# A change to a kernel

A Trainium2 kernel in Tile for eight cores. Each change is traced through the code before it is run; then its result is given, and at the end why.

## The inputs

From the reference program:

~~~python
D_MODEL = 2048
BATCH = 1
SEQ = 256
DEPTH = 2
N_META = 16
ATTN_HEADS = 16
ATTN_HEAD_DIM = 64
ATTN_WIDTH = ATTN_HEADS * ATTN_HEAD_DIM
Q_BLOCK = 128
CONV_WIDTH = D_MODEL - ATTN_WIDTH
CONV_K = 3
PROJ_WIDTH = 3 * ATTN_WIDTH + ATTN_HEADS + 3 * CONV_WIDTH
S5_GROUP = 16
S5_GROUPS = D_MODEL // S5_GROUP
S5_STATE = 64
S5_MIN_DECAY = 1e-4
S5_DT_MIN = 1e-3
S5_DT_MAX = 1e-1
FFN_HIDDEN = int(math.ceil(8 * D_MODEL / 3 / 256) * 256)
NORM_EPS = 1e-6
N_EVEN = (DEPTH + 1) // 2
N_ODD = DEPTH // 2
kernel_name = "fox_shortconv_s5_hybrid_trunk"
~~~

The reference program's inputs, by name, type and shape, before any split over the cores:

~~~text
x: bfloat16 [1, 256, 2048]
meta_tokens: bfloat16 [16, 2048]
norm_g: bfloat16 [2, 4, 2048]
ab_w_in: bfloat16 [1, 2048, 6160]
ab_b_f: bfloat16 [1, 16]
ab_conv_w: bfloat16 [1, 3, 1024]
ab_conv_b: bfloat16 [1, 1024]
ab_w_o: bfloat16 [1, 2048, 2048]
s5_a_re: bfloat16 [1, 128, 64]
s5_a_im: bfloat16 [1, 128, 64]
s5_log_step: bfloat16 [1, 128]
s5_b_re: bfloat16 [1, 128, 64, 16]
s5_b_im: bfloat16 [1, 128, 64, 16]
s5_c_re: bfloat16 [1, 128, 16, 64]
s5_c_im: bfloat16 [1, 128, 16, 64]
s5_d: bfloat16 [1, 2048]
s5_w_glu1: bfloat16 [1, 2048, 2048]
s5_w_glu2: bfloat16 [1, 2048, 2048]
ffn_w_gate: bfloat16 [2, 2048, 5632]
ffn_w_up: bfloat16 [2, 2048, 5632]
ffn_w_down: bfloat16 [2, 5632, 2048]
~~~

## The kernel

This version passes the check below. Parts that the changes do not touch are left out, as marked.

~~~python
import numpy as np
from concourse import mybir, bass
from concourse.masks import make_identity
AF = mybir.ActivationFunctionType
ALU = mybir.AluOpType
AX = mybir.AxisListType
BF = mybir.dt.bfloat16
F32 = mybir.dt.float32
AXES = ("core_a", "core_b", "hbm")
L = 272
LR = 256
NCH = 34
# ... lines 13 to 50 left out
def kernel(tc, ins, outs):
    nc = tc.nc
    V, S, P, T, SY = nc.vector, nc.scalar, nc.gpsimd, nc.tensor, nc.sync
    GROUP = [list(range(8))]
    out = outs[0]
    def tt(eng, o, a, b, op):
        return eng.tensor_tensor(out=o, in0=a, in1=b, op=op)
    def mul(eng, o, a, b):
        return tt(eng, o, a, b, ALU.mult)
    def add(eng, o, a, b):
        return tt(eng, o, a, b, ALU.add)
    def sub(eng, o, a, b):
        return tt(eng, o, a, b, ALU.subtract)
    def ts(eng, o, a, s1, op0, s2=None, op1=None):
        if op1 is None:
            return eng.tensor_scalar(out=o, in0=a, scalar1=s1, scalar2=None, op0=op0)
        return eng.tensor_scalar(out=o, in0=a, scalar1=s1, scalar2=s2, op0=op0, op1=op1)
    def stt(o, a, s, b, op0, op1):
        return V.scalar_tensor_tensor(out=o, in0=a, scalar=s, in1=b, op0=op0, op1=op1)
    def act(o, a, f, **kw):
        return S.activation(out=o, in_=a, func=f, **kw)
    import contextlib
    stack = contextlib.ExitStack()
    with stack:
        cp = stack.enter_context(tc.sbuf_pool(name="const", bufs=1))
# ... lines 76 to 78 left out
        ap_ = stack.enter_context(tc.sbuf_pool(name="acts", bufs=1))
        def big(tag, name, shape, dt=BF):
            return ap_.tile(shape, dt, name=name, tag="big" + tag, bufs=1)
        def f2(name, shape=None, dt=F32):
            return ap_.tile(shape or [128, 2, L], dt, name=name, tag="f2", bufs=5)
        def f1(name, shape=None, dt=F32):
            return ap_.tile(shape or [128, L], dt, name=name, tag="f1", bufs=13)
        def hb(name, shape=None, dt=BF):
            return ap_.tile(shape or [128, L], dt, name=name, tag="hb", bufs=8)
        def c1(name, shape, dt=F32):
            return ap_.tile(shape, dt, name=name, tag="c1", bufs=6)
# ... lines 90 to 92 left out
        def msc(name, dt=F32):
            return pp.tile([128, 512 if dt == F32 else 1024], dt, name=name, tag="ms", bufs=2)
        stack.enter_context(tc.manual_schedule())
        wj = cp.tile([128, 512], BF, name="wj")
        def warm(n):
            ps = msc("warm")
            for _ in range(n):
                T.matmul(ps[:, :], lhsT=wj[:, 0:128], rhs=wj[:, :], start=True, stop=True)
        V.memset(wj[:], 0.0)
        pid = nc.partition_id()
        chain = []
        SYNC = mybir.DependencyInfo(mybir.DependencyClass.Sync, mybir.DependencyReason.DATA)
        def ld(out, in_, w=3):
            i = SY.dma_start(out=out, in_=in_)
            if len(chain) >= w:
# ... lines 108 to 114 stand in the diff
        junk = xj[:, 1, :]
        x = ins["x"][0]
        glt = cp.tile([128, 128], BF, name="glt")
        SY.dma_start(out=xt[2][0:16, :], in_=x[240:256, :])
        SY.dma_start(out=xt[0][0:16, :], in_=ins["meta_tokens"][:, :])
        SY.dma_start(out=xt[0][16:128, :], in_=x[0:112, :])
        SY.dma_start(out=glt[:], in_=ins["norm_g"].rearrange("l n (k p) -> (l n k) p", p=128))
        SY.dma_start(out=xt[1][:, :], in_=x[112:240, :])
# ... lines 123 to 130 left out
        nvec = cst[:, 266:308]
        wi = ins["ab_w_in"][0].rearrange("(k p) c -> p k c", p=128)
        wfg = cp.tile([128, 16, 2], BF, name="wfg")
        w8 = [dp.tile([128, 16, 256], BF, name=f"win{i}", offset=8192 * i) for i in range(3)]
        colb = {"q": 0, "k": 1024, "v": 2048, "gc": 3072 + 16 + 1024, "xc": 3072 + 16 + 2048, "gb": 3072 + 16}
        slot = {"q": (0, 0), "k": (0, 1), "v": (1, 0), "gc": (1, 1), "xc": (2, 0), "gb": (2, 1)}
# ... lines 137 to 144 stand in the diff
        SY.dma_start(out=s5ab[0:8, :], in_=ins["s5_a_re"][0].rearrange("(q r) p -> q (r p)", r=2))
        SY.dma_start(out=s5ab[8:16, :], in_=ins["s5_a_im"][0].rearrange("(q r) p -> q (r p)", r=2))
        lsb = cp.tile([128, 8], BF, name="lsb")
        lsv = ins["s5_log_step"].rearrange("o (q r) -> r o q", r=2)
        for r in range(2):
            SY.dma_start(out=lsb[64 * r:64 * r + 64, :], in_=lsv[r].broadcast_to([64, 8]))
        load_in("k")
        SY.dma_start(out=cst[:], in_=ctab[:, :])
        for n in ("v", "gc", "xc"):
            load_in(n)
        cwc = cp.tile([128, 4], BF, name="cwc")
# ... lines 156 to 161 stand in the diff
            ld(out=wo[:, 4 * h:4 * h + 4], in_=wov[:, 4 * h:4 * h + 4])
        bw = cp.tile([128, 2, 8, 16], BF, name="bw")
        for ri, n in enumerate(("s5_b_re", "s5_b_im")):
            bv = ins[n][0].rearrange("(q r) p h -> r p q h", r=2)
            for r in range(2):
                SY.dma_start(out=bw[64 * r:64 * r + 64, ri], in_=bv[r])
        cw_in = cp.tile([128, 2, 2, 64], BF, name="cw_in")
        for ri, n in enumerate(("s5_c_re", "s5_c_im")):
            SY.dma_start(out=cw_in[:, ri], in_=ins[n][0].rearrange("(t g) h p -> (g h) t p", t=2))
        dcol = cp.tile([128, 2], BF, name="dcol")
        SY.dma_start(out=dcol[:], in_=ins["s5_d"][0].rearrange("(t p) -> p t", p=128))
        g13b = cp.tile([128, 256], BF, name="g13b")
        def load_ffn(l):
            wgu = wp.tile([128, 16, 1408], BF, name=f"wgu{l}", tag="wgu")
            gv = ins["ffn_w_gate"][l].rearrange("(k p) c -> p k c", p=128)
# ... lines 177 to 192 left out
        wgu0, wd0 = load_ffn(0)
        ld(out=selst[:], in_=etab[:, :, :])
        identb = cp.tile([128, 128], BF, name="identb")
        make_identity(nc, identb[:])
        identf = cp.tile([128, 128], F32, name="identf")
        P.tensor_copy(out=identf[:], in_=identb[:])
        onesf = cp.tile([128, 128], F32, name="onesf")
# ... lines 200 to 217 left out
        MAGIC = 12582912.0
        P1, P2 = 6.28125, 0.0019350051879882812
        P3 = float(2 * np.pi - P1 - P2)
        def s5_a():
            abp = msc("abp", BF)
            T.transpose(abp[:, 0:16], s5ab[:], identb[0:16, 0:16])
            ab = cp.tile([128, 2, 8], F32, name="ab")
            S.copy(out=ab[:].rearrange("p a b -> p (a b)"), in_=abp[:, 0:16])
            lam = t8("lam")
            ts(P, lam[:], ab[:, 0], -1e-4, ALU.min)
            dl = t8("dl")
            act(dl[:], lsb[:], AF.Exp)
            x1, ang = t8("x1"), t8("ang")
            mul(P, x1[:], lam[:], dl[:])
            mul(P, ang[:], ab[:, 1], dl[:])
            em, po, mk, xs, kq, rg = [t8(n) for n in ("em", "po", "mk", "xs", "kq", "rg")]
            act(em[:], x1[:], AF.Exp)
            ts(P, kq[:], ang[:], float(1.0 / (2 * np.pi)), ALU.mult)
            ts(P, kq[:], kq[:], MAGIC, ALU.add)
            ts(P, kq[:], kq[:], -MAGIC, ALU.add)
            for c in (P1, P2, P3):
                ts(P, rg[:], kq[:], -c, ALU.mult)
                add(P, ang[:], ang[:], rg[:])
            ts(P, ang[:], ang[:], 3.1415925, ALU.min, -3.1415925, ALU.max)
# ... lines 242 to 247 stand in the diff
            for d in (7, 6, 5, 4, 3, 2):
                mul(P, po[:], po[:], xs[:])
                ts(P, po[:], po[:], 1.0 / d, ALU.mult, 1.0, ALU.add)
            mul(P, po[:], po[:], xs[:])
            ts(P, mk[:], x1[:], -0.35, ALU.is_ge)
# ... lines 253 to 270 stand in the diff
            act(tab[:, 1], at[:], AF.Sin)
            act(sh[:], at[:, 1], AF.Sin, scale=0.5)
            act(at[:], at[:], AF.Abs)
            act(tab[:, 0], at[:], AF.Sin, scale=-1.0, bias=hpi[:])
            S.preload_act_table_set(LNEXP)
            return ab, lam, em, mn, tab, sh
        def s5_small(ab, lam, em, mn, tab, sh):
            pw = cp.tile([128, 2, 9, 8], F32, name="pw")
            for r in range(2):
                mul(V, pw[:, r], mn[:], tab[:, r, 0:9])
            cm1, nr, den, t1, cr, ci, dn2 = [t8(n) for n in ("cm1", "nr", "den", "t1", "cr", "ci", "dn2")]
            ni = pw[:, 1, 1]
            stt(cm1[:], sh[:], -2.0, sh[:], ALU.mult, ALU.mult)
            mul(V, nr[:], em[:], tab[:, 0, 1])
            mul(V, den[:], lam[:], lam[:])
            mul(V, t1[:], ab[:, 1], ab[:, 1])
            add(V, nr[:], nr[:], cm1[:])
            add(V, den[:], den[:], t1[:])
            mul(V, cr[:], nr[:], lam[:])
            mul(V, t1[:], ni, ab[:, 1])
            V.reciprocal(out=dn2[:], in_=den[:])
            mul(V, ci[:], ni, lam[:])
            add(V, cr[:], cr[:], t1[:])
            mul(V, t1[:], nr[:], ab[:, 1])
            mul(V, cr[:], cr[:], dn2[:])
            sub(V, ci[:], ci[:], t1[:])
            mul(V, ci[:], ci[:], dn2[:])
            bb = cp.tile([128, 2, 8, 16], F32, name="bb")
            tb = cp.tile([128, 2, 8, 16], F32, name="tb")
            crb = cr[:].unsqueeze(2).to_broadcast([128, 8, 16])
            cib = ci[:].unsqueeze(2).to_broadcast([128, 8, 16])
            mul(V, bb[:, 0], bw[:, 0], crb)
            mul(V, tb[:, 0], bw[:, 1], cib)
            mul(V, bb[:, 1], bw[:, 1], crb)
            sub(V, bb[:, 0], bb[:, 0], tb[:, 0])
            mul(V, tb[:, 1], bw[:, 0], cib)
            add(V, bb[:, 1], bb[:, 1], tb[:, 1])
            MD = cp.tile([128, 2, 8, 33], F32, name="MD")
            V.tensor_copy(out=MD[:], in_=mn[:, 8].unsqueeze(1).unsqueeze(3).to_broadcast([128, 2, 8, 33]))
            V.memset(MD[:, :, :, 0:1], 0.0)
            CT = cp.tile([128, 2, 8, 16], F32, name="CT")
            cps = msc("cps", BF)
            for ri in range(2):
                for tt_ in range(2):
                    T.transpose(cps[0:64, (ri * 2 + tt_) * 128:(ri * 2 + tt_ + 1) * 128], cw_in[:, ri, tt_, :], identb[:])
            cpv = cps[0:64, 0:512].rearrange("p (a q r h) -> p a q r h", a=2, q=8, r=2)
            for r in range(2):
                for ri in range(2):
                    S.copy(out=CT[64 * r:64 * r + 64, ri], in_=cpv[:, ri, :, r, :])
            RT = [tab[:, r, 9:42, :].rearrange("p c q -> p q c") for r in range(2)]
            return bb, pw, CT, RT, MD
# ... lines 322 to 326 left out
        rcx = cp.tile([128, 3], F32, name="rcx")
        act(rcx[:], ssx[:], AF.Ln, scale=1.0 / 2048.0, bias=epsc[:])
        act(rcx[:], rcx[:], AF.Exp, scale=-0.5)
        warm(14)
        G = cp.tile([128, 8, 16], F32, name="G")
        Go = cp.tile([128, 8, 2], F32, name="Go")
        gps = msc("gps", BF)
        T.transpose(gps[:, 0:128], glt[:], identb[:])
        V.tensor_copy(out=G[:].rearrange("p a b -> p (a b)"), in_=gps[:, 0:128])
        xg2 = big("B", "xg2", [128, 16, L])
        for kk in range(0, 16, 2):
            tp = pp.tile([128, 2, L], BF, name="tp", tag="acc", bufs=6)
            for j in range(2):
                k = kk + j
                for i, n in ((0, 128), (1, 128), (2, 16)):
# ... lines 342 to 348 stand in the diff
                T.matmul(ps[:m, 0:L], lhsT=w[:, k, c0:c0 + m], rhs=u0[:, k, :], start=(k == 0), stop=(k == 15))
            return ps
        def wsl(n):
            i, h = slot[n]
            return w8[i], h * 128
# ... lines 354 to 368 stand in the diff
        negc3 = hb("negc3", [66, L])
        P.memset(negc3[:], 0.0)
        P.memset(sel[:], 0.0)
# ... lines 372 to 394 stand in the diff
        nmid = hb("nmid", [2, L])
        V.tensor_copy(out=negc3[0:2, :], in_=negc[:])
        sub(V, mnz[:], negc[:], negc3[0:2, :])
# ... lines 398 to 410 stand in the diff
        gg = cp.tile([128, 2, 2], F32, name="gg")
        mul(V, gg[:, 0, :], Go[:, 1, :], Go[:, 2, :])
        mul(V, gg[:, 1, :], Go[:, 5, :], Go[:, 6, :])
        QT = ((0, 128), (128, 128), (256, 16))
# ... lines 415 to 419 left out
        for qt, (q0, qn) in enumerate(QT):
            kn = q0 + qn
            for hh in range(2):
                b0 = 64 * hh
                sv = sview(qt, hh)
# ... lines 425 to 430 stand in the diff
            nm = c1("nm", [128, 2])
            sm = c1("sm", [128, 2])
            pe = ap_.tile([128, 2, L], BF, name=f"pe{qt}", tag="f1", bufs=13)
            for hh in range(2):
                V.tensor_reduce(out=nm[:qn, hh:hh + 1], in_=sview(qt, hh), axis=AX.X, op=ALU.max, negate=True)
            for hh in range(2):
                act(pe[:qn, hh, :kn], sview(qt, hh), AF.Exp, bias=nm[:qn, hh:hh + 1], accum_out=sm[:qn, hh:hh + 1])
            pes.append((pe, sm))
        vtp = msc("vtp", BF)
        for i, n in ((0, 128), (1, 128), (2, 16)):
            T.transpose(vtp[:n, i * 128:(i + 1) * 128], vT[:, i * 128:i * 128 + n], identb[:])
        vtok = ap_.tile([128, 3, 128], BF, name="vtok")
        S.copy(out=vtok[:, 0:2, :].rearrange("p a b -> p (a b)"), in_=vtp[:, 0:256])
        S.copy(out=vtok[0:16, 2, :], in_=vtp[0:16, 256:384])
        for pe, sm in pes:
            qn = QT[pes.index((pe, sm))][1]
            kn = sum(QT[pes.index((pe, sm))])
# ... lines 448 to 453 stand in the diff
            pe = pes[qt][0]
            tps = msc("tps", BF)
            tv = tps[:, 0:2 * (qt + 1) * qn].rearrange("p (h b q) -> p h b q", h=2, b=qt + 1)
            for hh in range(2):
                for kb in range(qt + 1):
                    kbn = min(128, kn - kb * 128)
                    T.transpose(tv[:kbn, hh, kb, :], pe[:qn, hh, kb * 128:kb * 128 + kbn], identb[:qn, :qn])
# ... lines 461 to 464 left out
        oT = hb("oT")
        ops = acc("ops")
        for hh in range(2):
            b0 = 64 * hh
# ... lines 469 to 483 stand in the diff
        ts(V, cv[:], zc[:, 0:L], cwf[:, 0:1], ALU.mult, cwf[:, 3:4], ALU.add)
        stt(cv[:], zc[:, 1:L + 1], cwf[:, 1:2], cv[:], ALU.mult, ALU.add)
        stt(cv[:], zc[:, 2:L + 2], cwf[:, 2:3], cv[:], ALU.mult, ALU.add)
        mul(V, cv[:], cv[:], r0b[:])
        ps = proj(*wsl("gb"), 128, "gbps")
        cT = hb("cT")
        mul(V, cT[:], ps[:, 0:L], cv[:])
        agA = ap_.tile([128, 16, L], BF, name="agA")
        agM = ap_.tile([128, 8, 2, L], BF, name="agM")
        agH0 = hp.tile([128, 44, L], BF, name="agH0", offset=0)
        agS = [ap_.tile([24, L], F32, name=f"agS{i}") for i in range(5)]
        agF = ap_.tile([128, 8, 2], F32, name="agF")
        def fl3(a):
            return a.rearrange("p a b c -> p a (b c)")
        def rstd_from(ps_ap, n, name, hcopy=None):
            r = f1(name)
            ln = f1("ln")
            act(ln[:, 0:n], ps_ap, AF.Ln, bias=epsc[:])
            if hcopy is not None:
                act(hcopy[:, 0:n], ln[:, 0:n], AF.Exp, scale=-0.5)
            act(r[:, 0:n], ln[:, 0:n], AF.Exp, scale=-0.5)
            return r
        def colsum(srcs, n, name):
            st = pp.tile([1, 512], F32, name=name, tag="ms", bufs=2)
            for i, s in enumerate(srcs):
                T.matmul(st[0:1, 0:n], lhsT=onesb[:], rhs=s, start=(i == 0), stop=(i == len(srcs) - 1))
            sb = f1("stsb", [1, L])
            V.tensor_copy(out=sb[0:1, 0:n], in_=st[0:1, 0:n])
            return sb
        def bcast_sum(ag, n, name):
            ps = pp.tile([128, 512], F32, name=name, tag="ms", bufs=2)
            T.matmul(ps[:, 0:n], lhsT=invd[:], rhs=ag[0:8, 0:n], start=True, stop=True)
# ... lines 516 to 522 stand in the diff
            for t in range(2):
# ... lines 524 to 532 stand in the diff
                extra()
            cc.wait_inc(sems[1], i1, acquire=[agsA[0:8, 0:n]])
            rp = bcast_sum(agsA, n, pre + "rp")
            r1h = hb(pre + "r1h")
            r1 = rstd_from(rp[:, 0:n], n, "r1", r1h)
            cc.wait_inc(sems[0], i0, acquire=[agm[:, :, 0, 0:n]])
            cc.wait_inc(sems[2], i2, acquire=[agm[:, :, 1, 0:n]])
            u2 = big("C" if gi == 0 else "D", pre + "u2", [128, 16, L])
            u2v = u2[:, :, 0:n].rearrange("p (r t) f -> p r t f", t=2)
            for t, ra, re in ((0, 0, 2), (0, 2, 5), (0, 5, 8), (1, 0, 4), (1, 4, 8)):
                rb = r1h[:, 0:n].unsqueeze(1).to_broadcast([128, re - ra, n])
                mul(V, u2v[:, ra:re, t, :], agm[:, ra:re, t, 0:n], rb)
                add(V, u2v[:, ra:re, t, :], u2v[:, ra:re, t, :], base_u(ra, re, t))
            h1 = f2(pre + "h1")
            rb = r1[:, 0:n].unsqueeze(1).to_broadcast([128, 2, n])
            mul(V, h1[:, :, 0:n], mg[:, :, 0:n], rb)
# ... lines 549 to 569 stand in the diff
                    m, ga, ua, rr = 64, gp[0:64, 0:n], gp[64:128, 0:n], r2[64:128, 0:n]
                g1 = f1("g1")
                u1 = f1("u1")
                mul(V, g1[:m, 0:n], ga, r2[:m, 0:n])
                act(g1[:m, 0:n], g1[:m, 0:n], AF.Silu)
                mul(V, u1[:m, 0:n], ua, rr)
                hd = hb("hd")
                mul(V, hd[:m, 0:n], g1[:m, 0:n], u1[:m, 0:n])
                if t < 5:
                    dst = agH[:, 8 * t:8 * t + 8, 0:n]
                    incs.append((ag_send(cc, dst, hd[:, 0:n], sems[t], "R p f -> S p R f"), dst))
                else:
# ... lines 582 to 609 stand in the diff
            def pwh(r, n, h):
                return pw[:, r, 0:n, 4 * h:4 * h + 4].unsqueeze(3).to_broadcast([128, n, 4, 16])
            def vh(a, r, n, h):
                return a[:, r, 4 * h:4 * h + 4].unsqueeze(1).to_broadcast([128, n, 4, 16])
            E = V
            bbp = cp.tile([128, 2, 8, 32], BF, name="bbp")
            for r in range(2):
                ts(E, bbp[:, :, :, 16 * r:16 * r + 16], bb[:], padm[:, r:r + 1], ALU.mult)
            for src, n, dst in ((bb, 8, WT), (CT, 9, GD)):
                for ri in range(2):
                    for h in range(2):
                        hs = slice(4 * h, 4 * h + 4)
                        ta = f2("ta", [128, 9, 4, 16])
                        tb2 = f2("tb2", [128, 9, 4, 16])
                        mul(E, ta[:, 0:n], pwh(0, n, h), vh(src, ri, n, h))
                        mul(E, tb2[:, 0:n], pwh(1, n, h), vh(src, 1 - ri, n, h))
                        if dst is WT:
                            wa, wb = [a[:, 0:n].rearrange("p n q h -> p (n q) h").unsqueeze(2).to_broadcast([128, 32, 2, 16]) for a in (ta, tb2)]
                            tt(E, WT[:, ri, h].rearrange("p n q r h -> p (n q) r h"), wa, wb, ALU.add if ri else ALU.subtract)
                        elif ri == 0:
                            sub(E, dst[:, ri, :, hs, :], ta[:, 0:n], tb2[:, 0:n])
                        else:
                            stt(fl3(dst[:, ri, :, hs, :]), fl3(ta[:, 0:n]), -1.0, fl3(tb2[:, 0:n]), ALU.mult, ALU.subtract)
                        yield
            CW = big("A", "CW", [128, 2, 8, 8, 32])
            for ri in range(2):
                for r in range(2):
                    ts(E, CW[:, ri, :, :, 16 * r:16 * r + 16], GD[:, ri, 1:9], padm[:, r:r + 1], ALU.mult)
                yield
            WTT = big("B", "WTT", [128, 2, 2, 8, 128])
            mw = maskw.unsqueeze(1).to_broadcast([128, 4, 128])
            for tt_ in range(2):
                for ri in range(2):
                    for dh in range(2):
                        wps = msc("wps", BF)
                        for d in range(4):
# ... lines 646 to 652 stand in the diff
                    q = tt_ * 4 + qq
                    for ri in range(2):
                        T.matmul(kps[32 * qq:32 * qq + 32, 0:128], lhsT=bbp[:, ri, q, :], rhs=GD[:, ri, 0:8, q, :],
                                 start=(ri == 0), stop=(ri == 1), tile_position=(0, 32 * qq))
                kv = kps[:, 0:128].rearrange("p (d h) -> p d h", d=8).unsqueeze(2).to_broadcast([128, 8, 8, 16])
                mv = maskg.unsqueeze(1).unsqueeze(3).to_broadcast([128, 8, 8, 16])
                mul(V, KB[:, tt_], kv, mv)
                k0 = KB[:, tt_, 0].rearrange("p a b -> p (a b)")
                dcf = c1("dcf", [128, 1])
                V.tensor_copy(out=dcf[:], in_=dcol[:, tt_:tt_ + 1])
# ... lines 663 to 675 stand in the diff
                for _ in range(n):
                    next(gen, None)
            cc.wait_inc(sm_[1], i1, acquire=[agA[:, 0:8, :]])
            mp = [acc(f"mp{t}") for t in range(2)]
            for k in range(8):
                for t in range(2):
                    T.matmul(mp[t][:, 0:L], lhsT=wo[:, k, 128 * t:128 * t + 128], rhs=agA[:, k, :], start=(k == 0), stop=False)
            cc.wait_inc(sm_[0], i0, acquire=[agA[:, 8:16, :]])
            for t in range(2):
                for k in range(8, 16):
# ... lines 686 to 696 stand in the diff
                    T.matmul(fp[t][:, 0:L], lhsT=wd0[:, k, 128 * t:128 * t + 128], rhs=agH0[:, k, :], start=(k == 0), stop=(k == 43))
                if k % 3 == 2:
                    step()
            for _ in gen:
                pass
            CW, WTT, KB = s5res
            glu = []
            for n in ("s5_w_glu1", "s5_w_glu2"):
                w = hp.tile([128, 16, 256], BF, name=n, offset=8192 * len(glu))
                gv = ins[n][0].rearrange("(k p) c -> p k c", p=128)
# ... lines 707 to 709 left out
            wgu1, wd1 = load_ffn(1)
# ... lines 711 to 726 left out
            i3 = ag_send(cc, agS[2][:], s3[:], sm_[6], "R p f -> S (R p) f")
            cc.wait_inc(sm_[6], i3, acquire=[agS[2][:]])
# ... lines 729 to 732 left out
            s6 = f1("s6")
            mul(V, s6[:], sps3[2][:, 0:L], r5[:])
            stt(s6[:], sps3[1][:, 0:L], 2.0, s6[:], ALU.mult, ALU.add)
            mul(V, s6[:], s6[:], r5[:])
            add(V, s6[:], s6[:], shh[:])
            r6 = rstd_from(s6[:], L, "r6")
            h2 = f2("h2")
            r5b = r5[:].unsqueeze(1).to_broadcast([128, 2, L])
            mul(V, h2[:], fg[:], r5b)
            add(V, h2[:], h2[:], h1[:])
            u6 = f1("u6", [128, 2, L], BF)
            for t in range(2):
                stt(u6[:, t, :], h2[:, t, :], Go[:, 4, t:t + 1], r6[:], ALU.mult, ALU.mult)
            h2g = f1("h2g", [128, 2, LR], BF)
# ... lines 747 to 753 stand in the diff
        S.preload_act_table_set("gelu_apprx_tanh_and_others")
        u6v = u6[:].rearrange("p t (c j) -> p t c j", j=8)
        spq = [acc(f"sq{i}") for i in range(4)]
        spv = [a[:, 0:136].rearrange("p (r t c) -> p r t c", r=2, t=2) for a in spq]
        for t_ in range(2):
            for ri in range(2):
                for j in range(8):
                    for qq in range(4):
                        T.matmul(spv[qq][:, ri, t_, :], lhsT=WTT[32 * qq:32 * qq + 32, t_, ri, 7 - j, :],
# ... lines 763 to 780 left out
        V.tensor_tensor_scan(out=fl(zz[:]), data0=fl(MD[:]), data1=fl(vv[:]), initial=0.0, op0=ALU.mult, op1=ALU.add)
# ... lines 782 to 799 left out
        sm_ = cc.sems
        i0 = ag_send(cc, agG[:, :, 0, :], gl[:, 0, :], sm_[0], "R p f -> S p R f")
        i5 = ag_send(cc, agG[:, :, 1, :], gl[:, 1, :], sm_[6], "R p f -> S p R f")
        cc.wait_inc(sm_[0], i0, acquire=[agG[:, :, 0, :]])
        zp = [[acc(f"zp{w}{t}") for t in range(2)] for w in range(2)]
        m1 = f2("m1", [128, 2, LR])
        for k in KORD[:8]:
            for t in range(2):
                for w in range(2):
                    T.matmul(zp[w][t][:, 0:LR], lhsT=glu[w][:, k, 128 * t:128 * t + 128], rhs=agA[:, k, 0:LR], start=(k == 0), stop=False)
        cc.wait_inc(sm_[6], i5, acquire=[agG[:, :, 1, :]])
        for t in range(2):
            for w in (1, 0):
                for k in KORD[8:]:
                    T.matmul(zp[w][t][:, 0:LR], lhsT=glu[w][:, k, 128 * t:128 * t + 128], rhs=agA[:, k, 0:LR], start=False, stop=(k == 15))
            sg = f1("sg", [128, LR])
            act(sg[:], zp[1][t][:, 0:LR], AF.Exp, scale=-1.0)
            ts(V, sg[:], sg[:], 1.0, ALU.add)
            V.reciprocal(out=sg[:], in_=sg[:])
            mul(V, m1[:, t, :], zp[0][t][:, 0:LR], sg[:])
# ... lines 820 to 831 stand in the diff
            for tt_ in range(2):
                for t in range(2):
                    T.transpose(h3p[:, tt_ * 256 + t * 128: tt_ * 256 + (t + 1) * 128], h3b[:, t, tt_ * 128:(tt_ + 1) * 128], identb[:])
            h3t = f1("h3t", [128, 2, 256], BF)
            V.tensor_copy(out=h3t[:].rearrange("p a b -> p (a b)"), in_=h3p[:, 0:512])
            fq = [acc(f"fq{t}") for t in range(2)]
            for k in range(44):
                for t in range(2):
                    T.matmul(fq[t][:, 0:256], lhsT=agH1[:, k, 128 * t:128 * t + 128], rhs=wd1[:, k, :], start=(k == 0), stop=(k == 43))
        agO = agA[:].rearrange("p a b -> p (a b)")[:, 0:4096].rearrange("p (t r f) -> p t r f", t=2, r=8)
        agX = agR[:].rearrange("p r t f -> p (r t f)").rearrange("p (t r f) -> p t r f", t=2, r=8)
        with tc.collective(replica_groups=GROUP, shared_outs=[agA[:], agR[:], agF[:]], sems=3) as cc:
            sm_ = cc.sems
            i0 = ag_send(cc, agX, h3t[:], sm_[0], "R p t f -> S p t R f")
# ... lines 846 to 852 left out
            i2 = ag_send(cc, agO, fo[:], sm_[2], "R p t f -> S p t R f")
            cc.wait_inc(sm_[0], i0, acquire=[agR[:]])
            cc.wait_inc(sm_[1], i1, acquire=[agF[:]])
            cc.wait_inc(sm_[2], i2, acquire=[agA[:]])
# ... lines 857 to 866 left out
~~~

## The check

Each version is built for the chip and then run in the instruction-level simulator with its race detector on. The run must end, and the outputs must be finite and agree with the reference within bounds. A version can fail by a data race, a semaphore race, a deadlock, NaN or inf, wrong values, a read of memory that it has not written, or a refusal by the build. The simulator fills memory that was never written with NaN and refuses most reads of bytes that still belong to an earlier tile. Tile gives a tile its slot at its first write; tiles of one tag take their slots in the order in which the code first writes them, while other ready work may be reordered; a deadlock over slots is found when the kernel is built.

## Change 1, to the kernel above

~~~diff
--- before.py
+++ after.py
@@ -108,7 +108,6 @@
                 tc.add_manual_dep(i.ins, chain[-w].ins.name, SYNC, reason="bounded loads")
             chain.append(i)
         x01 = big("A", "x01", [128, 2, 2048])
-        xT = big("D", "xT", [128, 16, L])
         u0 = big("C", "u0", [128, 16, L])
         xj = big("B", "xj", [128, 2, 2048])
         xt = [x01[:, 0, :], x01[:, 1, :], xj[:, 0, :]]
@@ -137,8 +136,8 @@
         def load_in(n):
             i, h = slot[n]
             SY.dma_start(out=w8[i][:, :, h * 128:(h + 1) * 128], in_=wi[:, :, bass.ds(pid * 128 + colb[n], 128)])
+        SY.dma_start(out=wfg[:], in_=wi[:, :, bass.ds(pid * 2 + 3072, 2)])
         load_in("q")
-        SY.dma_start(out=wfg[:], in_=wi[:, :, bass.ds(pid * 2 + 3072, 2)])
         bfc = cp.tile([2, 1], BF, name="bfc")
         SY.dma_start(out=bfc[:], in_=ins["ab_b_f"].rearrange("o h -> h o"))
         s5ab = cp.tile([16, 128], BF, name="s5ab")
@@ -156,6 +155,12 @@
         SY.dma_start(out=cwc[:, 0:3], in_=ins["ab_conv_w"][0].rearrange("j c -> c j"))
         SY.dma_start(out=cwc[:, 3:4], in_=ins["ab_conv_b"].rearrange("o c -> c o"))
         load_in("gb")
+        xo = ap_.tile([128, 3, 256], BF, name="xo", tag="KB", bufs=1)
+        oc = bass.ds(pid * 256, 256)
+        SY.dma_start(out=xo[0:16, 0], in_=ins["meta_tokens"][:, oc])
+        SY.dma_start(out=xo[16:128, 0], in_=x[0:112, oc])
+        SY.dma_start(out=xo[:, 1], in_=x[112:240, oc])
+        SY.dma_start(out=xo[0:16, 2], in_=x[240:256, oc])
         wo = big("A", "wo", [128, 16, 256])
         wov = ins["ab_w_o"][0].rearrange("(k p) c -> p k c", p=128)
         for h in range(4):
@@ -242,6 +247,8 @@
             mn = cp.tile([128, 9, 8], F32, name="mn")
             mul(P, mn[:], nvec[:, 0:9].unsqueeze(2).to_broadcast([128, 9, 8]), x1[:].unsqueeze(1).to_broadcast([128, 9, 8]))
             act(mn[:], mn[:], AF.Exp)
+            return ab, lam, em, ang, mn, x1, po, mk, xs
+        def s5_po(x1, po, mk, xs, em):
             ts(P, em[:], em[:], -1.0, ALU.add)
             ts(P, xs[:], x1[:], -0.4, ALU.max)
             ts(P, po[:], xs[:], 1.0 / 8, ALU.mult, 1.0, ALU.add)
@@ -253,18 +260,20 @@
             sub(P, po[:], po[:], em[:])
             mul(P, po[:], po[:], mk[:])
             add(P, em[:], em[:], po[:])
-            return ab, lam, em, ang, mn
-        def s5_t(ab, lam, em, ang, mn):
+        def s5_t(ab, lam, em, ang, mn, x1, po, mk, xs):
             at = cp.tile([128, 42, 8], F32, name="at")
             kt = f2("kt", [128, 42, 8])
-            mul(V, at[:], nvec.unsqueeze(2).to_broadcast([128, 42, 8]), ang[:].unsqueeze(1).to_broadcast([128, 42, 8]))
-            ts(V, kt[:], at[:], float(1.0 / (2 * np.pi)), ALU.mult)
-            ts(V, kt[:], kt[:], MAGIC, ALU.add)
-            ts(V, kt[:], kt[:], -MAGIC, ALU.add)
-            f3 = lambda a: a[:].rearrange("p a b -> p (a b)")
+            mul(P, at[:], nvec.unsqueeze(2).to_broadcast([128, 42, 8]), ang[:].unsqueeze(1).to_broadcast([128, 42, 8]))
+            ts(P, kt[:], at[:], float(1.0 / (2 * np.pi)), ALU.mult)
+            ts(P, kt[:], kt[:], MAGIC, ALU.add)
+            ts(P, kt[:], kt[:], -MAGIC, ALU.add)
+            kw = f2("kw", [128, 42, 8])
             for c in (P1, P2, P3):
-                stt(f3(at), f3(kt), -c, f3(at), ALU.mult, ALU.add)
-            ts(V, at[:], at[:], 3.1415925, ALU.min, -3.1415925, ALU.max)
+                ts(P, kw[:], kt[:], -c, ALU.mult)
+                add(P, at[:], at[:], kw[:])
+            ts(P, at[:], at[:], 3.1415925, ALU.min, -3.1415925, ALU.max)
+            return ab, lam, em, mn, at, x1, po, mk, xs
+        def s5_sin(ab, lam, em, mn, at, *_):
             tab = cp.tile([128, 2, 42, 8], F32, name="tab")
             sh = t8("sh")
             S.preload_act_table_set("silu_and_others")
@@ -342,7 +351,16 @@
                     T.transpose(tp[:, j, i * 128:i * 128 + n], xt[i][:n, k * 128:(k + 1) * 128], identb[:n, :n])
             for j in range(2):
                 ts(V, u0[:, kk + j, :], tp[:, j, :], G[:, 0, kk + j:kk + j + 1], ALU.mult)
-            S.copy(out=xT[:, kk:kk + 2, :], in_=tp[:])
+                act(xg2[:, kk + j, :], tp[:, j, :], AF.Copy, scale=G[:, 2, kk + j:kk + j + 1])
+            warm(1)
+            if kk == 10:
+                r0p = msc("r0p")
+                for i, n in ((0, 128), (1, 128), (2, 16)):
+                    dg = f1("dg", [128, 128])
+                    ts(V, dg[:n, :n], identf[:n, 0:n], rcx[:n, i:i + 1], ALU.mult)
+                    T.matmul(r0p[:, i * 128:i * 128 + n], lhsT=onesf[:n, :], rhs=dg[:n, :n], start=True, stop=True)
+                r0b = f1("r0b")
+                V.tensor_copy(out=r0b[:], in_=r0p[:, 0:L])
         def proj(w, c0, m, name):
             ps = acc(name)
             for k in range(16):
@@ -354,15 +372,6 @@
         qT = hb("qT")
         kT = hb("kT")
         vT = hb("vT")
-        qps = proj(*wsl("q"), 128, "qps")
-        r0p = msc("r0p")
-        for i, n in ((0, 128), (1, 128), (2, 16)):
-            dg = f1("dg", [128, 128])
-            ts(V, dg[:n, :n], identf[:n, 0:n], rcx[:n, i:i + 1], ALU.mult)
-            T.matmul(r0p[:, i * 128:i * 128 + n], lhsT=onesf[:n, :], rhs=dg[:n, :n], start=True, stop=True)
-        r0b = f1("r0b")
-        V.tensor_copy(out=r0b[:], in_=r0p[:, 0:L])
-        stt(qT[:], qps[:, 0:L], 0.125, r0b[:], ALU.mult, ALU.mult)
         r0s = f1("r0s")
         mul(P, r0s[:], r0b[:], r0b[:])
         sel = cp.tile([66, 2, 128], BF, name="sel")
@@ -372,23 +381,19 @@
         for h in range(2):
             for b in (0, 32, 64):
                 P.tensor_copy(out=sel[b:b + 2, h, :], in_=identf[b:b + 2, b + h:b + h + 1].to_broadcast([2, 128]))
-        def xg(eng, k0, k1):
-            for k in range(k0, k1):
-                if eng is S:
-                    act(xg2[:, k, :], xT[:, k, :], AF.Copy, scale=G[:, 2, k:k + 1])
-                else:
-                    ts(V, xg2[:, k, :], xT[:, k, :], G[:, 2, k:k + 1], ALU.mult)
         fps = proj(wfg, 0, 2, "fps")
+        bff = cp.tile([2, 1], F32, name="bff")
+        V.tensor_copy(out=bff[:], in_=bfc[:])
         zf = f1("zf", [2, L])
         mul(V, zf[:], fps[0:2, 0:L], r0b[0:2, :])
-        ts(V, zf[:], zf[:], bfc[:], ALU.add)
         az = f1("az", [2, L])
-        act(az[:], zf[:], AF.Abs)
+        act(az[:], zf[:], AF.Abs, bias=bff[:])
         act(az[:], az[:], AF.Exp, scale=-1.0)
         act(az[:], az[:], AF.Ln, bias=1.0)
         mnz = f1("mnz", [2, L])
-        ts(V, mnz[:], zf[:], 0.0, ALU.min)
-        xg(V, 0, 3)
+        ts(V, mnz[:], zf[:], bff[:], ALU.add, 0.0, ALU.min)
+        s5a = s5_a()
+        qps = proj(*wsl("q"), 128, "qps")
         sub(V, mnz[:], az[:], mnz[:])
         negc = f1("negc", [2, L])
         V.tensor_tensor_scan(out=negc[:], data0=ones1[:], data1=mnz[:], initial=0.0, op0=ALU.mult, op1=ALU.add)
@@ -398,13 +403,11 @@
         V.tensor_copy(out=nmid[:], in_=mnz[:])
         S.copy(out=negc3[32:34, :], in_=nmid[:])
         sub(V, negc3[64:66, :], mnz[:], nmid[:])
-        s5a = s5_a()
-        xg(S, 10, 16)
+        stt(qT[:], qps[:, 0:L], 0.125, r0b[:], ALU.mult, ALU.mult)
         ps = proj(*wsl("k"), 128, "kps")
         mul(V, kT[:], ps[:, 0:L], r0b[:])
         V.tensor_copy(out=maskb[:], in_=cst[:, 0:128])
         V.tensor_copy(out=Go[:], in_=G[:, :, bass.ds(pid * 2, 2)])
-        xg(V, 3, 10)
         vps = proj(*wsl("v"), 128, "vps")
         mul(V, vT[:], vps[:, 0:L], r0b[:])
         xown = f1("xown", [128, 2, L], BF)
@@ -425,6 +428,8 @@
                 T.matmul(sv, lhsT=qT[b0:b0 + 64, q0:kn], rhs=kT[b0:b0 + 64, 0:kn], start=True, stop=False)
                 T.matmul(sv, lhsT=sel[:, hh, 0:qn], rhs=negc3[:, 0:kn], start=False, stop=False)
                 T.matmul(sv[:, q0:kn], lhsT=identb[:qn, :qn], rhs=maskb[:qn, :qn], start=False, stop=True)
+        gcp = proj(*wsl("gc"), 128, "gcps")
+        s5t = s5_t(*s5a)
         pes = []
         for qt, (q0, qn) in enumerate(QT):
             kn = q0 + qn
@@ -448,6 +453,8 @@
             V.reciprocal(out=sm[:qn], in_=sm[:qn])
             for hh in range(2):
                 ts(V, pe[:qn, hh, :kn], pe[:qn, hh, :kn], sm[:qn, hh:hh + 1], ALU.mult)
+        gcs = f1("gcs")
+        mul(V, gcs[:], gcp[:, 0:L], r0s[:])
         pT = ap_.tile([128, 2, 3, L], BF, name="pT", tag="GD", bufs=1)
         for qt, (q0, qn) in enumerate(QT):
             kn = q0 + qn
@@ -469,15 +476,11 @@
             for kb, (k0, kbn) in enumerate(QT):
                 T.matmul(ops[b0:b0 + 64, k0:L], lhsT=vtok[:kbn, kb, b0:b0 + 64], rhs=pT[:kbn, hh, kb, k0:L],
                          start=(kb == 0), stop=(kb == 2), skip_group_check=True)
-        gcs = f1("gcs")
         zc = f1("zc", [128, L + 2])
         P.memset(zc[:, 0:2], 0.0)
         cwf = cp.tile([128, 4], F32, name="cwf")
         P.tensor_copy(out=cwf[:], in_=cwc[:])
-        ps = proj(*wsl("gc"), 128, "gcps")
         V.tensor_copy(out=oT[:], in_=ops[:, 0:L])
-        mul(V, gcs[:], ps[:, 0:L], r0s[:])
-        s5t = s5_t(*s5a)
         ps = proj(*wsl("xc"), 128, "xcps")
         mul(V, zc[:, 2:], ps[:, 0:L], gcs[:])
         cv = f1("cv")
@@ -516,7 +519,7 @@
             return ps
         def ag_send(cc, dst, src, sem, pat, **sizes):
             return cc.remote_dma_broadcast_einops(dst, src, remote_sem=sem, repeat=pat, sizes=sizes or None)
-        def mixer_out(cc, sems, mps, n, base, agm, agsA, agsB, gi, base_u, hown, pre, extra=None):
+        def mixer_out(cc, sems, mps, n, base, agm, agsA, gi, base_u, hown, pre, extra=None):
             mgg = f1(pre + "mgg", [128, 2, L], BF)
             mg = f2(pre + "mg")
             msq = f1(pre + "msq", [128, 2, L], BF)
@@ -524,9 +527,9 @@
                 ts(V, mgg[:, t, 0:n], mps[t], gg[:, gi, t:t + 1], ALU.mult)
                 act(msq[:, t, 0:n], mps[t], AF.Square)
             i0 = ag_send(cc, agm[:, :, 0, 0:n], mgg[:, 0, 0:n], sems[0], "R p f -> S p R f")
+            i2 = ag_send(cc, agm[:, :, 1, 0:n], mgg[:, 1, 0:n], sems[2], "R p f -> S p R f")
             sb = colsum([msq[:, t, 0:n] for t in range(2)], n, pre + "cs")
             i1 = ag_send(cc, agsA[0:8, 0:n], sb[0:1, 0:n], sems[1], "R p f -> S (R p) f")
-            i2 = ag_send(cc, agm[:, :, 1, 0:n], mgg[:, 1, 0:n], sems[2], "R p f -> S p R f")
             for t in range(2):
                 act(mg[:, t, 0:n], mps[t], AF.Copy, scale=Go[:, 4 * gi + 1, t:t + 1])
             if extra:
@@ -549,21 +552,23 @@
             add(V, h1[:, :, 0:n], h1[:, :, 0:n], hown)
             hsq = f1(pre + "hsq", [128, 2, L], BF)
             act(hsq[:, :, 0:n], h1[:, :, 0:n], AF.Square)
+            return u2, h1, hsq
+        def s2_send(cc, hsq, n, agsB, sem, pre):
             sb2 = colsum([hsq[:, t, 0:n] for t in range(2)], n, pre + "cs2")
-            i3 = ag_send(cc, agsB[0:8, 0:n], sb2[0:1, 0:n], sems[3], "R p f -> S (R p) f")
-            cc.wait_inc(sems[3], i3, acquire=[agsB[0:8, 0:n]])
+            return ag_send(cc, agsB[0:8, 0:n], sb2[0:1, 0:n], sem, "R p f -> S (R p) f")
+        def s2_recv(cc, i3, n, agsB, sem, pre):
+            cc.wait_inc(sem, i3, acquire=[agsB[0:8, 0:n]])
             rp2 = bcast_sum(agsB, n, pre + "rp2")
+            r2 = rstd_from(rp2[:, 0:n], n, "r2")
             shh = f1(pre + "shh")
             V.tensor_copy(out=shh[:, 0:n], in_=rp2[:, 0:n])
-            r2 = rstd_from(rp2[:, 0:n], n, "r2")
-            return u2, h1, r2, shh
+            return r2, shh
         KORD = [2 * r + t for t in range(2) for r in range(8)]
-        def ffn_hidden(cc, sems, u2, r2, n, wgu, agH, pre, extra=None):
+        def ffn_hidden(cc, sems, u2, st, n, wgu, agH, pre, extra=None):
             incs = []
-            S.preload_act_table_set("silu_and_others")
             def mm(ps, c0, k):
                 T.matmul(ps[:, 0:n], lhsT=wgu[:, k, c0:c0 + 128], rhs=u2[:, k, 0:n], start=(k == 0), stop=(k == 15))
-            def finish(t, gp, up):
+            def finish(t, gp, up, r2):
                 if t < 5:
                     m, ga, ua, rr = 128, gp[:, 0:n], up[:, 0:n], r2[:, 0:n]
                 else:
@@ -582,28 +587,35 @@
                     dst = agH[:, 40:44, 0:n]
                     incs.append((ag_send(cc, dst, hd[:64, 0:n], sems[t], "R (a p) f -> S (R p) a f", a=4), dst))
             head = [(acc(pre + "g"), acc(pre + "u")) for _ in range(2)]
-            for k in KORD:
+            hsq, agsB, s2s = st
+            for ki, k in enumerate(KORD):
+                if ki == 12:
+                    i3 = s2_send(cc, hsq, n, agsB, s2s, pre)
                 for t in range(2):
                     mm(head[t][0], 128 * t, k)
                     mm(head[t][1], 768 + 128 * t, k)
-            for t in range(2):
-                finish(t, *head[t])
-            if extra:
-                extra()
             for t in range(2, 6):
                 gp = acc(pre + "g")
                 up = acc(pre + "u") if t < 5 else None
                 for k in KORD:
                     mm(gp, 128 * t, k)
+                if t == 2:
+                    r2, shh = s2_recv(cc, i3, n, agsB, s2s, pre)
+                    S.preload_act_table_set("silu_and_others")
+                    for th in range(2):
+                        finish(th, *head[th], r2)
+                        if extra:
+                            extra()
                 if t < 5:
                     for k in KORD:
                         mm(up, 768 + 128 * t, k)
-                finish(t, gp, up)
+                finish(t, gp, up, r2)
                 if extra:
                     extra()
             S.preload_act_table_set(LNEXP)
             for t, (i, d) in enumerate(incs):
                 cc.wait_inc(sems[t], i, acquire=[d])
+            return r2, shh
         def s5_big(bb, pw, CT, res):
             WT = big("D", "WT", [128, 2, 2, 8, 4, 2, 16])
             GD = ap_.tile([128, 2, 9, 8, 16], BF, name="GD", tag="GD", bufs=1)
@@ -646,7 +658,7 @@
                             T.transpose(wps[:, d * 128:(d + 1) * 128], WT[:, ri, tt_, 4 * dh + d].rearrange("p q r h -> p (q r h)"), identb[:])
                         mul(V, WTT[:, tt_, ri, 4 * dh:4 * dh + 4], wps[:, 0:512].rearrange("p (a b) -> p a b", a=4), mw)
                         yield
-            KB = ap_.tile([128, 2, 8, 8, 16], BF, name="KB")
+            KB = ap_.tile([128, 2, 8, 8, 16], BF, name="KB", tag="KB", bufs=1)
             for tt_ in range(2):
                 kps = msc("kps2")
                 for qq in range(4):
@@ -663,13 +675,18 @@
                 stt(k0, identf, dcf[:], k0, ALU.mult, ALU.add)
                 yield
             res.extend((CW, WTT, KB))
-        outsA = [agA[:], agM[:], agS[0][:], agS[1][:]]
-        with tc.collective(replica_groups=GROUP, shared_outs=outsA, sems=6) as cc:
+        outsA = [agA[:], agM[:], agS[0][:]]
+        with tc.collective(replica_groups=GROUP, shared_outs=outsA, sems=5) as cc:
             sm_ = cc.sems
             i1 = ag_send(cc, agA[:, 0:8, :], oT[:], sm_[1], "R p f -> S p R f")
+            s5_po(*s5t[5:], s5t[2])
             i0 = ag_send(cc, agA[:, 8:16, :], cT[:], sm_[0], "R p f -> S p R f")
-            bb, pw, CT, RT, MD = s5_small(*s5t)
-            V.tensor_copy(out=xown[:], in_=xT[:, bass.ds(pid * 2, 2), :])
+            bb, pw, CT, RT, MD = s5_small(*s5_sin(*s5t))
+            xop = msc("xop", BF)
+            for t in range(2):
+                for i, n in ((0, 128), (1, 128), (2, 16)):
+                    T.transpose(xop[:, t * L + i * 128:t * L + i * 128 + n], xo[:n, i, t * 128:t * 128 + 128], identb[:n, :n])
+            S.copy(out=xown[:].rearrange("p a b -> p (a b)"), in_=xop[:, 0:2 * L])
             s5res = []
             gen = s5_big(bb, pw, CT, s5res)
             def step(n=1):
@@ -686,11 +703,11 @@
                     T.matmul(mp[t][:, 0:L], lhsT=wo[:, k, 128 * t:128 * t + 128], rhs=agA[:, k, :], start=False, stop=(k == 15))
             def base0(ra, re, t):
                 return xg2[:].rearrange("p (r t) f -> p r t f", t=2)[:, ra:re, t, :]
-            u2, h1, r2, shh = mixer_out(cc, sm_[2:6], [mp[t][:, 0:L] for t in range(2)], L, None, agM, agS[0], agS[1], 0, base0, xown[:], "a",
+            u2, h1, hsq = mixer_out(cc, sm_[2:5], [mp[t][:, 0:L] for t in range(2)], L, None, agM, agS[0], 0, base0, xown[:], "a",
                                     lambda: step(2))
-        with tc.collective(replica_groups=GROUP, shared_outs=[agH0[:], agS[2][:]], sems=7) as cc:
+        with tc.collective(replica_groups=GROUP, shared_outs=[agH0[:], agS[1][:], agS[2][:]], sems=8) as cc:
             sm_ = cc.sems
-            ffn_hidden(cc, sm_[0:6], u2, r2, L, wgu0, agH0, "f0", step)
+            _, shh = ffn_hidden(cc, sm_[0:6], u2, (hsq, agS[1], sm_[7]), L, wgu0, agH0, "f0", step)
             fp = [acc(f"fp{t}") for t in range(2)]
             for k in range(44):
                 for t in range(2):
@@ -747,7 +764,7 @@
             for t in range(2):
                 ts(V, h2g[:, t, :], h2[:, t, 16:], Go[:, 6, t:t + 1], ALU.mult)
         agR = big("C", "agR", [128, 8, 2, LR])
-        outsB = [agR[:], agA[:], agM[:], agS[3][:], agS[4][:]]
+        outsB = [agR[:], agA[:], agM[:], agS[3][:]]
         cc_ctx = tc.collective(replica_groups=GROUP, shared_outs=outsB, sems=7)
         cc = cc_ctx.__enter__()
         i4 = ag_send(cc, agR[:], h2g[:], cc.sems[5], "R p t f -> S p R t f")
@@ -820,12 +837,12 @@
         def base1(ra, re, t):
             return agR[:, ra:re, t, :]
         cc.wait_inc(sm_[5], i4, acquire=[agR[:]])
-        u4, h3, r4, _ = mixer_out(cc, sm_[1:5], [m1[:, t, :] for t in range(2)], LR, None, agM, agS[3], agS[4], 1, base1, h2[:, :, 16:], "b")
+        u4, h3, hsq1 = mixer_out(cc, sm_[1:4], [m1[:, t, :] for t in range(2)], LR, None, agM, agS[3], 1, base1, h2[:, :, 16:], "b")
         cc_ctx.__exit__(None, None, None)
         agH1 = hp.tile([128, 44, LR], BF, name="agH1", offset=0)
-        with tc.collective(replica_groups=GROUP, shared_outs=[agH1[:]], sems=6) as cc:
+        with tc.collective(replica_groups=GROUP, shared_outs=[agH1[:], agS[4][:]], sems=7) as cc:
             sm_ = cc.sems
-            ffn_hidden(cc, sm_, u4, r4, LR, wgu1, agH1, "f1")
+            ffn_hidden(cc, sm_, u4, (hsq1, agS[4], sm_[6]), LR, wgu1, agH1, "f1")
             h3b = f1("h3b", [128, 2, LR], BF)
             V.tensor_copy(out=h3b[:], in_=h3[:, :, 0:LR])
             h3p = msc("h3p", BF)
~~~

### Trace

1. Hunks in order.
- `xT` (tag bigD) is gone.
- The `wfg` load moves ahead of `load_in("q")`.
- New `xo` [128,3,256] BF takes tag "KB", with four loads.
- `s5_a` is split into `s5_a` and `s5_po`. `s5_t` moves to `P` with a new f2 tile `kw`, and `s5_sin` takes the table part.
- The transpose loop now writes `xg2` (tag bigB) directly from `tp` by ACT, adds `warm(1)`, and computes `r0b` at `kk == 10`.
- `xg` is removed, `bff` is added, and the q and gc projections move.
- `mixer_out` loses its second statistic, which becomes `s2_send`/`s2_recv` inside `ffn_hidden`.
- `KB` gains a tag. `xown` comes from transposes of `xo`. Semaphore counts become 5, 8 and 7.

2. Does anything still read `xT`? Its readers were `S.copy`, the `xg` helper and the `xown` copy. All three are removed or replaced in the diff. Tag bigD stays in use by `WT` and by the second `u2`, which have their own writes. Nothing dangling is printed.

3. `wfg` and `xo`. `wfg` is written by its DMA before `proj(wfg, 0, 2, "fps")`, as before. `xo[0:16,0]`, `xo[16:128,0]`, `xo[:,1]` and `xo[0:16,2]` are loaded. The `xop` transposes read `xo[:n, i, ...]` with n = 128, 128, 16, exactly those rows. Tokens 0..15 are meta, 16..127 are x 0..111, then 112..239, then 240..255, matching `xt`. `xo` is 1536 bytes in a slot sized by `KB`, 2*8*8*16*2 = 4096. `KB` is first written inside `s5_big`, whose generator is stepped after the `xop` transposes. `xo` can therefore be released first.

4. s5 tuples. `s5_a` returns nine values, and `s5_t` takes nine under the same names. `s5_t` returns (ab, lam, em, mn, at, x1, po, mk, xs), so `s5t[5:]` is x1, po, mk, xs and `s5t[2]` is em, matching `s5_po(x1, po, mk, xs, em)`. `s5_sin` takes five and swallows four. `em` is finished in `s5_po` before `s5_small` reads it. All Pool operands there are SBUF tiles, so the Pool ban on PSUM is not touched.

5. The transpose loop, first trip. At kk = 0, `tp` takes one of six slots: `tag="acc", bufs=6`. The tensor queue transposes `xt[0]`, `xt[1]` and `xt[2]` into it for j = 0, 1. Then `ts(V, u0[:, kk + j, :], tp[:, j, :], ...)` writes `u0` (bigC), and `act(xg2[:, kk + j, :], tp[:, j, :], AF.Copy, scale=G[:, 2, ...])` writes `xg2`. This ACT is the first write of `xg2`. The operands are legal: PSUM bf16 in, SBUF out, and a [128,1] F32 scale that is written just above from `gps`.

6. Which memory does `xg2` need? `xg2 = big("B", "xg2", [128, 16, L])` has tag "bigB" with `bufs=1`. The earlier holder of that tag is `xj = big("B", "xj", [128, 2, 2048])`. `xt = [x01[:, 0, :], x01[:, 1, :], xj[:, 0, :]]`, so `xt[2]` lives in `xj`. `xg2` obtains the slot at its first write, and that write must wait until every accessor of `xj` has finished.

Who reads `xj`? The transpose with (i, n) = (2, 16) reads `xt[2][:16, k * 128:(k + 1) * 128]` for every k from 0 to 15. The last read is at kk = 14, j = 1, k = 15. In the earlier form the loop only evacuated `tp` to `u0` and `xT`; `xg` wrote `xg2` after the whole loop, when the last `xj` read was already behind it.

7. Can the loop reach kk = 14 while the ACT of kk = 0 is held? The trips are kk = 0, 2, 4, 6, 8, 10, 12, 14, so eight `tp` tiles over six slots. Trips 0 to 10 fill the six slots. `warm` and `r0p` use tag "ms", so they do not add to acc, and they do not help either.

At kk = 12 the seventh `tp` needs a slot from an earlier one. The tile of kk = 0 is released only after all its accessors: the transposes, two `ts` on Vector, and two `act` into `xg2`. Vector can finish the `ts` of j = 0. The two ACTs cannot, since they await the bigB slot. The tiles of kk = 2 to 10 are in the same state, because each is also read by an ACT that writes `xg2`.

8. The circle is written out below.
- `act(xg2[:, 0, :], ...)` waits for the release of `xj`.
- The release of `xj` waits for the transposes of kk = 12 and 14, which read `xt[2]`.
- The transposes of kk = 12 wait for an acc slot.
- The acc slot waits for the release of a `tp`, which needs `act(xg2[:, 0, :], ...)` or a later ACT of the same kind.

Could reordering break it? The transposes of kk = 12 write only to `tp`, and no seventh acc slot exists. Tiles of one tag are first written in code order, so a later acc tile cannot slip in, and it would free nothing anyway. Could `xg2` sit elsewhere? One slot, `bufs=1`, gives no second place. Could partial release help? A tile's release depends on all its accessors, so no.

Lines 322 to 326 and 123 to 130 are left out; the printed loop itself indexes `xt[i]` and the printed diff context fixes `xt[2]` to `xj`.

9. The new `kk == 10` block: `r0p` is one "ms" tile read by `V.tensor_copy`. `rcx` is set before the loop. `dg` and `r0b` are f1 tiles. Nothing here takes an `acc` slot.

10. Forget gate. `az = |zf + b|` through `bias=bff[:]`, and `mnz = min(zf + b, 0)` from raw `zf`. `bff` is cast from `bfc` before use. The values are equal to the earlier ones up to rounding.

11. Semaphores of the collectives. The first uses 0, 1 and `sm_[2:5]`, which is five. The second uses 0 to 5, 6 for `agS[2]` and 7 for `agS[1]`, which is eight. The third uses 0, 5, 6 and `sm_[1:4]`, within seven. The fourth uses 0 to 5 for the chunks and 6 for `agS[4]`. `agS[1]` and `agS[4]` moved into the collectives that now send them.

12. Acc slots in `ffn_hidden`: `head` takes four, `gp` of t = 2 makes five, and `up` comes after both `finish` calls on the head. Six suffice. `s2_recv` at t = 2 precedes the first `finish`, so `r2` exists at every use, and `shh` is returned. `hsq` is read by `colsum` at ki = 12, after its write in `mixer_out`.

13. Weighing. The places outside the transpose loop close on printed lines. The loop holds a circle between the one bigB slot and the six acc slots, independent of timing and schedule. Slot deadlocks are found when the kernel is built, so it comes before any simulated value or race. The forecast is that the build reports a deadlock, with `xg2` waiting for `xj` while the transposes of kk = 12 wait for a `tp` slot.

Verdict before the run: it deadlocks (chance of passing: 4 in 100).

### Result

The version deadlocked.

~~~text
concourse.bass_interp.DeadlockException: Deadlock detected!
Tile xg2_280 (needed by I-289, InstActivation from kernel.py::71) is waiting for a slot of tag 'bigB' of pool 'acts' (bufs=1); all of that tag's slots are held by xj_125.
Tile wo_164 (needed by I-165, InstDMACopy from kernel.py::106) is waiting for a slot of tag 'bigA' of pool 'acts' (bufs=1); all of that tag's slots are held by x01_123.
If the tiles on a line above must be live at the same time, raise bufs= for their tag or give some of them another tag.
Core 0, ins I-166, InstDMACopy from kernel.py::106 deadlocked waiting for instruction I-165, InstDMACopy from kernel.py::106 to start in instruction I-166
Core 0, ins I-167, InstDMACopy from kernel.py::106 deadlocked waiting for instruction I-166, InstDMACopy from kernel.py::106 to start in instruction I-167
Core 0, ins I-170, InstDMACopy from kernel.py::172 deadlocked waiting for instruction I-168, InstDMACopy from kernel.py::106 to start in instruction I-170
Core 0, ins I-171, InstDMACopy from kernel.py::172 deadlocked waiting for instruction I-170, InstDMACopy from kernel.py::172 to start in instruction I-171
Core 0, ins I-172, InstDMACopy from kernel.py::172 deadlocked waiting for instruction I-171, InstDMACopy from kernel.py::172 to start in instruction I-172
Core 0, ins I-175, InstDMACopy from kernel.py::175 deadlocked waiting for instruction I-173, InstDMACopy from kernel.py::172 to start in instruction I-175
Core 0, ins I-176, InstDMACopy from kernel.py::175 deadlocked waiting for instruction I-175, InstDMACopy from kernels/tile_ow
~~~

## Trying a fix

Steps 6 to 8 found this circle: `xg2_280`, needed by the ACT instruction I-289, waits for `bigB`, held by `xj_125`. `wo_164` behind `x01_123` is its consequence. The printed message is cut. The repair gives `xj` the `bigD` slot that `xT` vacated.

~~~diff
--- before.py
+++ after.py
@@ -110,5 +110,5 @@
         x01 = big("A", "x01", [128, 2, 2048])
         u0 = big("C", "u0", [128, 16, L])
-        xj = big("B", "xj", [128, 2, 2048])
+        xj = big("D", "xj", [128, 2, 2048])
         xt = [x01[:, 0, :], x01[:, 1, :], xj[:, 0, :]]
         junk = xj[:, 1, :]
~~~

`xg2` finds `bigB` empty, so each `tp` is released and the transposes finish. `bigD` next serves `WT`, written well after the last read of `xj`. `xj` takes 8192 bytes per partition, below the 8704 that the second `u2` already gives that slot, so the space does not grow. The risks are a left-out user of `bigD` and a fault hidden in the moved projections, the f1 tiles or the new statistic sends. Chance of passing: 82 in 100.

The patched version passed the check.

The run passed, so the forecast holds and the message's two slot waits are gone. It bears out no figure of the forecast by itself, and the version was not run on a chip. The patch cures the fault: the loop still writes `xg2` from `tp`, and no line of the change is taken back. `WT` now follows the last read of `xj`, where it formerly followed `xT`. The printed lines show no other place to mend.

## Why change 1 failed

The rule, from the check's text and `bufs=1`: the first write of a tile must not have to precede the last use of the tag's previous holder. In the kernel before the change the loop wrote `xT`, in `bigD`, and `xg` wrote `xg2` after the loop, when the last read of `xj` was behind it.

The message does not show that the `acc` slots close the circle: no printed line of the message names a `tp` tile.

On a chip. The build stops while the instructions are being ordered, so no program exists and nothing reaches a chip.

The trace in hindsight. The forecast was right, and steps 6 to 8 decided it. Step 2 is wrong on one point: `S.copy(out=xT[:, kk:kk + 2, :], in_=tp[:])` wrote `xT` and was not one of its readers, which were the `xg` helper and the `xown` copy. Its conclusion that nothing still reads `xT` holds, and the repair rests on it. The message prints no line for the `tp` wait that step 13 forecast. The trace did not follow `wo` waiting for `x01`, a consequence of the same stalled loop. The patched version leaves the code behind steps 3, 4, 10 and 11 untouched. Step 8 named lines left out but did not rest on them.

To carry over. When a write is moved into a loop, check whether its tile shares a one-slot tag with a tile that the same loop still reads, and whether the loop's staging tiles can be released without that write.
